# A change to a kernel

A Trainium2 kernel in raw Bass. Each change is traced through the code before it is run; then its result is given, and at the end why.

## The inputs

From the reference program:

~~~python
D_MODEL = 1024
BATCH = 1
SEQ = 256
DEPTH = 2
HEAD_DIM = 64
ROPE_THETA = 500000.0
ROPE_FRAC = 4
EPS = 1e-6
Q_BLOCK = 128
A_WIDTH = D_MODEL // 2
A_GROUPS = 4
A_GDIM = A_WIDTH // A_GROUPS
A_CHUNK = 128
B_HEADS = 8
B_QK_DIM = 32
B_V_DIM = 2 * B_QK_DIM
B_WIDTH = B_HEADS * B_V_DIM
C_WIDTH = D_MODEL // 2
C_KERNEL = 31
D_HEADS = 8
D_KV_GROUPS = 2
D_WIDTH = D_HEADS * HEAD_DIM
CMP_BLOCK = 32
CMP_STRIDE = 16
CMP_HIDDEN = 2 * HEAD_DIM
SLC_BLOCK = 64
SLC_TOPK = 16
WINDOW = 512
MEM_TOKENS = 256
M_HEADS = 4
M_WIDTH = M_HEADS * HEAD_DIM
MIX_WIDTH = A_WIDTH + B_WIDTH + M_WIDTH
EVEN_SPLITS = (A_WIDTH, A_WIDTH, A_WIDTH,
               2 * B_HEADS * B_QK_DIM, 2 * B_HEADS * B_QK_DIM, B_WIDTH, B_WIDTH,
               M_WIDTH, M_WIDTH)
ODD_SPLITS = (C_WIDTH, C_WIDTH, C_WIDTH,
              D_WIDTH, 6 * D_KV_GROUPS * HEAD_DIM, 3 * D_HEADS, D_WIDTH,
              M_WIDTH, M_WIDTH)
EVEN_IN = sum(EVEN_SPLITS)
ODD_IN = sum(ODD_SPLITS)
DEPTH_2 = 1
def setup_inputs(seed=0):
    out = dict(first_inputs(seed))
    for name, value in second_inputs(seed + 1).items():
        if name != "x":
            out[name + "_2"] = value
    return out
def setup_inputs(seed=0):
    import zlib
    import numpy as np
    out = dict(_drawn_inputs(seed))
    spreads = {}
    factors = {'mem_norm': 8.0,
     'l0_a_vnorm': 5.371,
     'l0_b_qnorm': 3.176,
     'l0_b_knorm': 3.023,
     'l0_b_lk1': 3.407,
     'l0_b_lq2': 200.0,
     'l0_b_subln': 3.843,
     'l0_m_qnorm': 8.0,
     'l0_m_knorm': 8.0,
     'l1_c_conv_b': 4.896,
     'l1_c_norm': 3.642,
     'l1_d_qnorm': 8.0,
     'l1_d_knorm': 8.0,
     'l1_d_cmp_pos_k': 21.539,
     'l1_d_cmp_pos_v': 31.072,
     'l1_m_qnorm': 8.0,
     'l1_m_knorm': 8.0,
     'norm1_w_2': 4.024,
     'merge_gate_b_2': 8.0,
     'ret_gn_w_2': 21.809,
     'lru_conv_b_2': 20.762,
     'lru_b_r_2': 49.715,
     'lru_b_i_2': 41.483,
     'norm2_w_2': 13.13,
     'ffn_conv_b_2': 19.313,
     'norm_f_w_2': 22.813}
    for name, (base, spread) in spreads.items():
        noise = np.random.default_rng([zlib.crc32(name.encode()), seed]).standard_normal(out[name].shape)
        drawn = base * np.exp(spread * noise) if base else spread * noise
        out[name] = __import__('jax').numpy.asarray(drawn.astype(out[name].dtype))
    for name, factor in factors.items():
        out[name] = (out[name] * factor).astype(out[name].dtype)
    return out
~~~

## The kernel

This version passes the check below. Parts that the changes do not touch are left out, as marked.

~~~python
from contextlib import ExitStack
import numpy as np
import concourse.bass as bass
from concourse import mybir
F32 = mybir.dt.float32
F32R = mybir.dt.float32r
I32 = mybir.dt.int32
ALU = mybir.AluOpType
ACT = mybir.ActivationFunctionType
AX_X = mybir.AxisListType.X
P = 128
S = 256
T = S // P
D = 1024
KT = D // P
CH = 512
HC = CH // 2
HALF = KT * HC
QUARTER = HALF // 2
LO_COLS = 256
# ... lines 21 to 23 left out
LEAD = 2
# ... lines 25 to 34 left out
FFN_STEPS = 6
EARLY = [("ident", P), ("causal", 3 * P), ("tril_t", P), ("cos0", 2 * 4), ("sin0", 2 * 4),
         ("mem_norm", KT), ("l0_norm", KT), ("a_vnorm", 512), ("a_bs", 4), ("a_ws_t", 512),
         ("b_qnorm", 32), ("b_knorm", 32), ("b_lq1", 32), ("b_lk1", 32), ("b_lq2", 32), ("b_lk2", 32),
         ("b_subln", 64), ("m0_qnorm", 64), ("m0_knorm", 64), ("m1_qnorm", 64), ("m1_knorm", 64),
         ("l1_norm", KT), ("cos1", 2 * 8), ("sin1", 2 * 8), ("cos_cmp", 8), ("sin_cmp", 8),
         ("cmp_mask", 2 * 16), ("cmp_valid", 2), ("conv_w", 4 * 31), ("conv_b", 4), ("c_norm", 512),
         ("d_qnorm", 64), ("d_knorm", 64), ("cmp_pos", 32), ("cmp_w2", 128), ("inv_freq", 64)]
LATE = [("norm1", KT), ("decay", RET_HEADS * 3 * P), ("ret_gn", KT), ("merge_b", 2 * KT), ("lru_conv_w", KT * 4),
        ("lru_conv_b", KT), ("lru_b_r", KT), ("lru_b_i", KT), ("lru_lambda", KT), ("norm2", KT),
        ("ffn_conv_w", 24 * 3), ("ffn_conv_b", 24), ("norm_f", D)]
def offsets(spec):
    out, at = {}, 0
    for name, width in spec:
        out[name] = (at, width)
        at += width
    return out, at
L0_FILL = ["a_v", "a_u", "a_g", "b_g"]
L1_FILL = ["c_b", "c_a", "c_g", "d_g"]
MIX_ORDER = ["gate_r0", "gate_l0", "gate_r1", "gate_l1", "lru_o0", "lru_o1", "ret_o0", "ret_o1"]
def out_halves(layer):
    return [(f"out{layer}_r", 0)] + [(f"out{layer}", c) for c in range(4)]
def both(names):
# ... lines 58 to 68 stand in the diff
        self.index = {n: i for i, n in enumerate(names)}
        self.after = {}
        assert len(self.index) == len(names)
    def slot(self, name):
        return self.index[name] % len(self.full)
    def claim(self, eng, name):
        turn = self.index[name] // len(self.full)
        if turn > 0:
            eng.wait_ge(self.free[self.slot(name)], turn)
    def arrived(self, eng, name):
        eng.wait_ge(self.full[self.slot(name)], self.index[name] // len(self.full) + 1)
    def read(self, eng, name):
        eng.wait_ge(self.free[self.slot(name)], self.index[name] // len(self.full) + 1)
    def filled(self, ins, name):
        ins.then_inc(self.full[self.slot(name)], 1)
    def freed(self, ins, name, eng):
        ins.then_inc(self.free[self.slot(name)], 1)
        self.read(eng, name)
class Milestones:
    def __init__(self, sem, names):
        self.sem, self.names, self.done = sem, names, 0
    def mark(self, ins, name, eng):
        assert self.names[self.done] == name, (self.names[self.done], name)
        self.done += 1
        ins.then_inc(self.sem, 1)
        eng.wait_ge(self.sem, self.done)
    def wait(self, eng, name):
        eng.wait_ge(self.sem, self.names.index(name) + 1)
class Chain:
    def __init__(self, eng, sem):
        self.eng, self.sem, self.count = eng, sem, 0
    def __call__(self, ins):
        self.count += 1
        ins.then_inc(self.sem, 1)
        self.eng.wait_ge(self.sem, self.count)
class Unit:
# ... lines 105 to 117 left out
    def cols(self, t, kb):
        at = self.keys[0] * t + P * kb
# ... lines 120 to 127 left out
    before = fill_after(i - 1, n) // KT if i else 0
    return range(before, fill_after(i, n) // KT)
def xpose_names():
# ... lines 131 to 137 left out
    out += [f"x2_{j}" for j in range(4)] + ["rq0", "rq1", "rk0", "rk1"] + [("ret", h) for h in range(RET_HEADS)]
    out += [f"ret_y{j}" for j in range(4)] + [f"x3_{j}" for j in range(4)]
    return out
def proj_names():
    out = []
    for b in ["kv0", "b_q", "b_k", "m_qg0", "b_v"] + L0_FILL + ["out0"] + \
# ... lines 144 to 151 stand in the diff
    return out
def build(nc, early_d, late_d, positions_d, x_d, mem_d, blocks_d, out_d):
    e_at, e_width = offsets(EARLY)
# ... lines 155 to 161 stand in the diff
        def sem(name):
            return ctx.enter_context(nc.semaphore(name))
        x = sb("x", [P, T, D])
        h_rows = sb("h_rows", [P, T, D])
        rows = sb("rows", [P, T, 4096])
        with ExitStack() as first_layers:
            h_whole, y_whole = ([first_layers.enter_context(nc.sbuf_tensor(n, [P, KT, S], F32))]
                                for n in ("h_whole", "y_whole"))
            mem_t = [first_layers.enter_context(nc.sbuf_tensor("mem_t", [P, KT, S], F32))]
            w_whole = first_layers.enter_context(nc.sbuf_tensor("w_whole", [P, WHOLE_SLOTS, HALF], F32))
# ... lines 172 to 177 stand in the diff
        attention = sb("attention", [P, 3584])
        mkv = attention[:, 0:2048].rearrange("p (l t n) -> p l t n", l=2, t=T)
        mk_t = attention[:, 2048:3072].rearrange("p (l a s) -> p l a s", l=2, a=2)
# ... lines 181 to 185 left out
        half_bias = sb("half_bias", [P, 4 * KT])
        decay_coef = sb("decay_coef", [P, 2, KT])
        lam_exp_in = sb("lam_exp_in", [P, KT])
# ... lines 189 to 217 left out
        psum = ctx.enter_context(nc.psum_tensor("psum", [P, 8, 512], F32))
        PROJ_BANK, SCORE_BANK, XPOSE_BANK = 0, 2, 5
        def E(name, rows_=P):
            at, width = e_at[name]
            return early[0:rows_, at:at + width]
        def L(name):
            at, width = l_at[name]
            return late[:, at:at + width]
        def out_tile(i):
# ... lines 227 to 247 stand in the diff
                     xpose_names())
        n_units = len(UNITS0) + len(UNITS1)
        score = Ring([sem(f"score_full{i}") for i in range(3)], [sem(f"score_free{i}") for i in range(3)],
# ... lines 251 to 255 left out
        normed = Milestones(sem("normed"), ["mem", "x0", "mk0", "q", "k", "mq0", "a_v", "y_m0", "y_a0", "y_b",
# ... lines 257 to 261 left out
        mean_ready = Milestones(sem("mean_ready"), [n for n, _ in NORMS])
        rstd_ready = Milestones(sem("rstd_ready"), [n for n, _ in NORMS])
        squares = Milestones(sem("squares"), ["mem", "x0", "x1", "x2", "x3", "final"])
        lam_dots = sem("lam_dots")
        lam_exp = sem("lam_exp")
        gate_m = Milestones(sem("gate_m"), [0, 1])
        fill_act = Milestones(sem("fill_act"), [(0, k, p) for p in range(8) for k in (("square", "tanh") if p < 4 else ("tanh",))] +
                              [(1, "tanh", p) for p in range(4, 8)])
        fill_poly = Milestones(sem("fill_poly"), [(0, p) for p in range(4)])
        ws_ready = sem("ws_ready")
        rest_done = sem("rest_done")
        x_ready = Milestones(sem("x_ready"), ["x1", "x2", "x3", "final"])
        gates_tanh = sem("gates_tanh")
        hid_tanh = Milestones(sem("hid_tanh"), ["k", "v"])
# ... lines 276 to 290 left out
        stored = sem("stored")
        def wait_half(eng, half):
# ... lines 293 to 298 stand in the diff
            return w[q // 2 % SPLIT_SLOTS][:, q % 2 * QUARTER:(q % 2 + 1) * QUARTER]
# ... lines 300 to 305 stand in the diff
        def slot_left(eng, part):
            if part > 0:
                last = max(j for j in whole_done if j % WHOLE_SLOTS == part - 1)
                eng.wait_ge(*whole_done[last])
            else:
                eng.wait_ge(*whole_done[whole_index[("kv1", 1)]])
        def out_ring(c):
            return (proj, PROJ_BANK) if c < 2 else (score, SCORE_BANK)
        def turned(eng, *names):
            for name in names:
                xpose.read(eng, name)
        def chunk_read(eng, name):
            for half in range(2):
                proj.read(eng, (name, half))
# ... lines 320 to 323 left out
        def conv_tap(f, tap):
            return E("conv_w")[:, 31 * f + tap:31 * f + tap + 1], conv_in[f][:, tap:tap + S], conv_out[:, f, :]
# ... lines 326 to 336 stand in the diff
                wait_half(pe, half)
# ... lines 338 to 343 stand in the diff
                return begun[0] if begun[0] else -LEAD
            def fill(ring, mm, name):
                ring.filled(mm, name)
                ring.after[name] = level()
# ... lines 348 to 355 left out
            def pick(pair, *at):
                return [part[at] for part in pair]
            def rows_piece(name, half, src, cols=HC):
                proj.claim(pe, (name, half))
                begin((name, half))
                w = half_view((name, half))
# ... lines 362 to 368 stand in the diff
                            ends((name, half), *full_value(proj, (name, half)))
                        if k % 2 == 1:
                            yield
            def features_piece(name, half, src):
                proj.claim(pe, (name, half))
                begin((name, half))
                w = half_view((name, half))
                for a in range(2):
# ... lines 377 to 383 stand in the diff
                        if k % 2 == 1:
                            yield
            def project(name, src, cols=(HC, HC)):
                for half in range(2):
                    for _ in rows_piece(name, half, src, cols[half]):
                        pass
            def keep_clock(ring, bank, name, n):
                ring.claim(pe, name)
                for _ in range(n):
                    nc.tensor.matmul(psum[:, bank + ring.slot(name), 0:S], ident, early[:, 0:S], start=True, stop=True)
            def turn_pair(name, tiles):
                xpose.claim(pe, name)
                bank = psum[:, XPOSE_BANK + xpose.slot(name), :]
                for j in range(2):
                    for t in range(T):
                        at = j * S + t * P
# ... lines 400 to 558 left out
            src_full.wait(pe, "cmp")
# ... lines 560 to 587 left out
            for c in range(2):
                for g in range(2):
                    at = (2 * c + g) * 64
# ... lines 591 to 634 left out
            for j in range(4):
                turn_pair(f"x2_{j}", lambda a, t: h_rows[:, t, (2 * j + a) * P:(2 * j + a + 1) * P])
            keep_clock(proj, PROJ_BANK, ("x_lru0", 0), 4)
            turned(pe, "x2_2", "x2_3")
            def project_features(name, src):
                for half in range(2):
                    for _ in features_piece(name, half, src):
                        pass
            project_features("x_lru0", h_t)
            project_features("x_lru1", h_t)
            project("r_q", h_t)
            project("r_k", h_t)
            project_features("y_lru0", h_t)
            project_features("y_lru1", h_t)
            for c, name in enumerate(("rq", "rk")):
# ... lines 650 to 656 stand in the diff
            for b in range(4):
                for c, name in enumerate("ri"):
                    use = (f"lru_{name}", b)
                    proj.claim(pe, use)
                    bank = psum[:, PROJ_BANK + proj.slot(use), :]
                    for j in range(2):
# ... lines 663 to 674 stand in the diff
            def retention_scores(h):
                i = n_units + h
                score.claim(pe, i)
# ... lines 678 to 691 left out
            for h in range(RET_HEADS):
# ... lines 693 to 695 left out
                if h == 1:
                    project("g_ret0", h_t)
            project("g_ret1", h_t)
            for name in MIX_ORDER[0:4]:
                project_features(name, h_t)
# ... lines 701 to 715 stand in the diff
                turn_pair(f"x3_{j}", lambda a, t: h_rows[:, t, (2 * j + a) * P:(2 * j + a + 1) * P])
            keep_clock(proj, PROJ_BANK, ("up_g0", 0), 4)
            turned(pe, "x3_2", "x3_3")
            def ffn_down(i):
                for h in range(2):
                    src_lo.wait(pe, f"ffn{2 * i + h}")
                    begin((f"down{i}", h))
                    w = half_view((f"down{i}", h), D)
                    for k in range(2):
                        for t in range(T):
                            for half in range(2):
                                mm = products(psum[:, 4 + 2 * t + half, :],
                                              pick(y_t, slice(None), 4 * (i % 2) + 2 * h + k, slice(t * P, (t + 1) * P)),
                                              pick(w, slice(None), k, slice(half * CH, (half + 1) * CH)),
# ... lines 730 to 732 left out
            for i in range(FFN_STEPS):
                project_features(f"up_g{i}", h_t)
                project_features(f"up_v{i}", h_t)
                if i >= 1:
                    ffn_down(i - 1)
            ffn_down(FFN_STEPS - 1)
        @block_.sync
        def _(sp):
            sp.dma_start(rows[:, :, 0:D], mem_d.rearrange("(t p) d -> p t d", p=P)).then_inc(loaded["mem"], 16)
            sp.dma_start(early[:, :], early_d).then_inc(loaded["early"], 16)
            sp.dma_start(x[:, :, :], x_d.rearrange("(t p) d -> p t d", p=P)).then_inc(loaded["x"], 16)
            sp.dma_start(positions[:, :], positions_d).then_inc(loaded["positions"], 16)
            for j in range(len(WHOLE)):
                if j >= WHOLE_SLOTS:
                    sp.wait_ge(*whole_done[j - WHOLE_SLOTS])
# ... lines 748 to 758 stand in the diff
        @block_.scalar
        def _(act):
            link = Chain(act, act_chain)
            split = [0]
            def split_to(n):
                while split[0] < min(n, len(HALVES)):
                    j = split[0]
                    if j >= SPLIT_SLOTS:
                        act.wait_ge(*half_done[j - SPLIT_SLOTS])
                    else:
                        slot_left(act, 2 * j)
                    for q in (2 * j, 2 * j + 1):
                        act.wait_ge(quarter_landed[q % RAW_SLOTS], 16 * (q // RAW_SLOTS + 1))
                        nc.scalar.activation(split_part(w_hi, q), raw[:, q % RAW_SLOTS, :],
                                             ACT.Copy).then_inc(w_hi_ready, 1)
                    split[0] += 1
            def arrive(ring, name):
                split_to(ring.after[name] + LEAD)
                ring.arrived(act, name)
            def settle(ring, name):
                split_to(ring.after[name] + LEAD)
# ... lines 780 to 785 stand in the diff
                if isinstance(gain, float):
                    ins = nc.scalar.activation(dst, bank.rearrange("p (a s) -> p a s", a=2), ACT.Copy, scale=gain)
                else:
                    for a in range(2):
                        ins = nc.scalar.activation(dst[:, a, :], bank[:, a * S:(a + 1) * S], ACT.Copy,
                                                   scale=gain[:, a:a + 1])
                src_hi.mark(ins, name, act)
            def source(name, dst, gain):
                arrive(xpose, name)
                bank = psum[:, XPOSE_BANK + xpose.slot(name), :]
                if isinstance(gain, float):
                    ins = nc.scalar.activation(dst, bank.rearrange("p (a s) -> p a s", a=2), ACT.Copy, scale=gain)
# ... lines 798 to 808 left out
            def upper(name, dst, src):
                src_full.wait(act, name)
                src_hi.mark(nc.scalar.activation(dst, src, ACT.Copy), name, act)
# ... lines 812 to 818 left out
            def copy_chunk(name, dst, cols=(HC, HC)):
                for half in range(2):
                    arrive(proj, (name, half))
                    c = slice(half * HC, half * HC + cols[half])
                    proj.freed(nc.scalar.activation(
                        dst[:, :, c], bank_of((name, half)).rearrange("p (t n) -> p t n", t=T)[:, :, 0:cols[half]],
                        ACT.Copy), (name, half), act)
# ... lines 826 to 834 left out
            def unit_evac(i, u):
# ... lines 836 to 841 left out
                nc.scalar.activation(probs_t[0:keys, i % 2, 0:n], psum[0:keys, XPOSE_BANK + xpose.slot(("unit", i)), 0:n],
                                     ACT.Copy).then_inc(probs_in, 1)
# ... lines 844 to 927 left out
            sources_hi("x2_", h_t, L("norm1"))
            def copy_features(name, c0, i0, func=ACT.Copy):
                for half in range(2):
                    arrive(proj, (name, half))
                    proj.freed(nc.scalar.activation(pair_of(c0, i0 + half),
                                                    bank_of((name, half)), func),
# ... lines 934 to 936 left out
            act.wait_ge(lam_neg_exp, 1)
            copy_features("x_lru0", 3072, 0)
# ... lines 939 to 945 stand in the diff
            for b in range(4):
                for c, name in enumerate("ri"):
                    use = (f"lru_{name}", b)
                    arrive(proj, use)
                    if name == "i" and b >= 2:
                        act.wait_ge(lru_in, b - 1)
                    for j in range(2):
                        f = 2 * b + j
                        dst = tile_of(3072, f) if name == "r" else act_tmp[:, b % 2, j * S:(j + 1) * S]
                        ins = nc.scalar.activation(dst, psum[:, PROJ_BANK + proj.slot(use), j * S:(j + 1) * S],
                                                   ACT.Tanh, scale=0.5, bias=half_bias[:, c * KT + f:c * KT + f + 1])
                    proj.freed(ins, use, act)
                for j in range(2):
                    f = 2 * b + j
                    link(nc.scalar.activation(tile_of(0, f), tile_of(3072, f), ACT.Exp,
                                              scale=decay_coef[:, 1, f:f + 1], bias=decay_coef[:, 1, f:f + 1]))
                    ins = nc.scalar.activation(tile_of(3072, f), tile_of(3072, f), ACT.Tanh,
# ... lines 963 to 975 stand in the diff
                    ins = nc.scalar.activation(h_rows[:, t, S * h:S * (h + 1)],
                                               psum[:, XPOSE_BANK + xpose.slot(("ret", h)), t * S:(t + 1) * S],
                                               ACT.Identity, accum_out=head_sums[:, t, h:h + 1])
                xpose.freed(ins, ("ret", h), act)
            for b in range(2):
                for half in range(2):
                    n = 2 * b + half
                    use = (f"g_ret{b}", half)
                    arrive(proj, use)
                    if n >= 2:
                        settle(proj, (f"g_ret{b - 1}", half))
                    nc.scalar.activation(act_tmp[:, n % 2, :], bank_of(use), ACT.Tanh, scale=0.5).then_inc(g_tanh, 1)
                    act.wait_ge(g_tanh, n + 1)
            for name in MIX_ORDER[0:4]:
                c, b = int(name[5] == "l"), int(name[6])
                if name == "gate_l0":
                    normed.wait(act, "g_ret")
                for half in range(2):
                    use = (name, half)
                    arrive(proj, use)
                    for a in range(2):
                        f = 4 * b + 2 * half + a
                        ins = nc.scalar.activation(
                            tile_of((1024, 2048)[c], f), bank_of(use)[:, a * S:(a + 1) * S], ACT.Tanh,
                            scale=0.5, bias=half_bias[:, (2 + c) * KT + f:(2 + c) * KT + f + 1])
# ... lines 1001 to 1009 stand in the diff
            sources_hi("x3_", h_t, L("norm2"))
            for i in range(FFN_STEPS):
                for half in range(2):
                    split_to(proj.after[(f"up_g{i}", half)] + LEAD)
                    act.wait_ge(conv_gate, 2 * i + half + 1)
                    part = rows[:, i % 2, 512 * half:512 * (half + 1)]
                    nc.scalar.activation(part, part, ACT.Gelu_apprx_tanh).then_inc(conv_gelu, 1)
                    act.wait_ge(conv_gelu, 2 * i + half + 1)
                for half in range(2):
                    split_to(proj.after[(f"up_v{i}", half)] + LEAD)
                    upper(f"ffn{2 * i + half}",
                          y_t[0][:, 4 * (i % 2) + 2 * half:4 * (i % 2) + 2 * half + 2, :].rearrange("p k s -> p (k s)"),
                          rows[:, i % 2, 1024 + 512 * half:1024 + 512 * (half + 1)])
            split_to(len(HALVES))
# ... lines 1024 to 1026 left out
        def _(vec):
            link = Chain(vec, vec_chain)
            V = nc.vector
            split = [0]
            def split_to(n):
                split[0] = max(split[0], min(n, len(HALVES)))
            def arrive(ring, name):
                split_to(ring.after[name] + LEAD)
                ring.arrived(vec, name)
# ... lines 1036 to 1041 left out
            def bank_of(use):
                return psum[:, PROJ_BANK + proj.slot(use), :]
            def by_tokens(ap):
                return ap.rearrange("p (t n) -> p t n", t=T)
            def source_lo(name, pair, k, gain):
                arrive(xpose, name)
                src_hi.wait(vec, name)
# ... lines 1049 to 1069 left out
            def lower(name, pair, at, src):
                src_hi.wait(vec, name)
                src_lo.mark(V.tensor_tensor(pair[1][at], src, pair[0][at].bitcast(F32), ALU.subtract), name, vec)
# ... lines 1073 to 1195 left out
            def unit_out(i, u, dst, factor, first):
# ... lines 1197 to 1203 left out
                part = dst[:, :, 64 * u.head:64 * (u.head + 1)]
# ... lines 1205 to 1265 left out
            def residual(layer):
                for c in range(4):
# ... lines 1268 to 1270 left out
                    part = x[:, :, c * HC:(c + 1) * HC]
# ... lines 1272 to 1286 left out
            for g in range(2):
                for jh in range(2):
                    at = g * S + 16 * jh
# ... lines 1290 to 1342 left out
            def piece1(p):
# ... lines 1344 to 1355 left out
                else:
                    at = 2048 if name == "c_g" else 2560
# ... lines 1358 to 1419 left out
            V.tensor_copy(lam_exp_in[:, :], scratch[:, 4 * KT:5 * KT]).then_inc(lam_neg, 1)
# ... lines 1421 to 1432 left out
            link(V.scalar_tensor_tensor(acc, acc, 2.0, scratch[:, 5 * KT:6 * KT], ALU.mult, ALU.add))
            link(V.tensor_scalar(decay_coef[:, 0, :], acc, 4.0, None, ALU.mult))
            V.tensor_scalar(decay_coef[:, 1, :], acc, -4.0, None, ALU.mult).then_inc(lru_coef, 1)
# ... lines 1436 to 1443 stand in the diff
                    for f in range(4 * b, 4 * b + 4):
                        w = L("lru_conv_w")[:, 4 * f + 3 - lag:4 * f + 4 - lag]
                        if lag == 0:
                            ins = V.tensor_scalar(xc(f), tile_of(3072, f), w, L("lru_conv_b")[:, f:f + 1],
                                                  ALU.mult, ALU.add)
                        else:
                            ins = V.scalar_tensor_tensor(xc(f)[:, lag:], tile_of(3072, f)[:, 0:S - lag], w,
                                                         xc(f)[:, lag:], ALU.mult, ALU.add)
                    if (b, lag) != (1, 3):
                        link(ins)
            src_full.mark(ins, "xc", vec)
            vec.wait_ge(sin_ready, 1)
            wide = [rows[:, j // 2, 1024 + 512 * (j % 2):1536 + 512 * (j % 2)] for j in range(4)]
# ... lines 1457 to 1463 stand in the diff
            for b in range(4):
                split_to(proj.after[("lru_i", b)] + LEAD)
                vec.wait_ge(lru_exp, b + 1)
                th = rows[:, b // 2, 3072 + 512 * (b % 2):3072 + 512 * (b % 2 + 1)]
                xin = h_rows[:, b // 2, 512 * (b % 2):512 * (b % 2 + 1)]
# ... lines 1469 to 1477 left out
            def decayed(h):
                i = n_units + h
                arrive(score, i)
                if h >= 2:
                    arrive(xpose, ("ret", h - 2))
                score.freed(V.tensor_tensor(probs_t[:, h % 2, 0:3 * P], psum[:, SCORE_BANK + score.slot(i), 0:3 * P],
# ... lines 1484 to 1489 left out
            chunk_settled("y_lru1")
            chunk_settled("y_lru0")
            for f in range(KT):
                ins = V.tensor_tensor(tile_of(3072, f), tile_of(3072, f), xc(f), ALU.mult)
            link(ins)
            for f in range(KT):
# ... lines 1496 to 1505 stand in the diff
                settle(xpose, ("ret", h))
            def retention_gate(b):
                for half in range(2):
                    n = 2 * b + half
                    use = (f"g_ret{b}", half)
                    arrive(proj, use)
                    vec.wait_ge(g_tanh, n + 1)
                    dst = rows[:, :, 2048 + 512 * b + HC * half:2048 + 512 * b + HC * (half + 1)]
                    proj.freed(V.scalar_tensor_tensor(dst, by_tokens(act_tmp[:, n % 2, :]), 1.0,
                                                      by_tokens(bank_of(use)), ALU.add, ALU.mult), use, vec)
# ... lines 1516 to 1526 left out
            normed.mark(V.tensor_tensor(h_rows[:, :, :], h_rows[:, :, :], rows[:, :, 2048:3072], ALU.mult), "g_ret", vec)
            sources_lo("ret_y", h_t, L("ret_gn"))
            for name, c0 in (("lru_o", 2048), ("ret_o", 1024)):
                for b in range(2):
                    for half in range(2):
                        use = (f"{name}{b}", half)
                        arrive(proj, use)
                        i = 2 * b + half
                        part = pair_of(c0, i)
# ... lines 1536 to 1544 stand in the diff
                    arrive(proj, use)
                    part = x[:, :, b * CH + half * HC:b * CH + (half + 1) * HC]
                    proj.freed(V.scalar_tensor_tensor(part, by_tokens(bank_of(use)), 0.5, part, ALU.mult, ALU.add),
                               use, vec)
            x_ready.mark(V.memset(lam_tmp[:, 7:8], 0.0), "x3", vec)
            norm_rows("x3", x, h_rows)
            sources_lo("x3_", h_t, L("norm2"))
            for i in range(FFN_STEPS):
                for half in range(2):
                    use = (f"up_g{i}", half)
                    arrive(proj, use)
# ... lines 1556 to 1586 left out
            vec.wait_ge(down_done, 2 * FFN_STEPS)
            for t in range(T):
                for half in range(2):
                    part = x[:, t, half * CH:(half + 1) * CH]
# ... lines 1591 to 1598 left out
        def _(pool):
            link = Chain(pool, pool_chain)
            split = [0]
            def split_to(n):
                while split[0] < min(n, len(HALVES)):
                    j = split[0]
                    for q in (2 * j, 2 * j + 1):
                        pool.wait_ge(w_hi_ready, q + 1)
                        if j < SPLIT_SLOTS:
                            slot_left(pool, 2 * j + 1)
                        lo, full, hi = split_part(w_lo, q), raw[:, q % RAW_SLOTS, :], split_part(w_hi, q)
                        for c in range(0, QUARTER, LO_COLS):
                            at = slice(c, c + LO_COLS)
                            ins = nc.gpsimd.tensor_tensor(lo[:, at], full[:, at], hi[:, at].bitcast(F32), ALU.subtract)
                        ins.then_inc(w_lo_ready, 1)
                    split[0] += 1
            link(nc.gpsimd.memset(minus_half[:, :], -0.5))
            def conv_steps():
                products_ = rope_tmp[:, :, :].rearrange("p (b a) s -> p b (a s)", b=2)
                for tap in range(31):
                    w, src, dst = conv_tap(CONV_POOL, tap)
                    part = dst if tap == 0 else products_[:, tap % 2, :]
# ... lines 1621 to 1623 left out
                    elif tap == 30:
                        nc.gpsimd.tensor_tensor(dst, dst, part, ALU.add).then_inc(conv_sums, 1)
# ... lines 1626 to 1641 left out
def layout(inputs):
# ... lines 1643 to 1695 left out
    def half(name, h):
        if name in ready:
            return ready[name][:, h * HALF:(h + 1) * HALF]
        w = blocks[name]
        if name.endswith("_r"):
            return tiles(w)
        if name.startswith("down"):
            return tiles(w[h * HC:(h + 1) * HC])
        w = w[:, h * HC:(h + 1) * HC]
        if w.shape[1] < HC:
            w = np.concatenate([w, np.zeros((D, HC - w.shape[1]), np.float32)], 1)
        return tiles(w)
    w0, w_out = f["l0_w_in"], f["l0_w_out"]
    blocks = {"kv0": f["l0_m_wkv"], "kv1": f["l1_m_wkv"], "a_u": w0[:, 0:512], "a_v": w0[:, 512:1024],
# ... lines 1710 to 1721 left out
    for n, at in (("r_q", 0), ("r_k", 512), ("r_v0", 1024), ("r_v1", 1536), ("g_ret0", 2048), ("g_ret1", 2560),
                  ("x_lru0", 3072), ("x_lru1", 3584), ("y_lru0", 4096), ("y_lru1", 4608), ("gate_r0", 5120),
                  ("gate_r1", 5632), ("gate_l0", 6144), ("gate_l1", 6656)):
        blocks[n] = w2[:, at:at + CH]
    for b in range(2):
        for n, w in (("ret_o", "w_ret_o_2"), ("lru_o", "w_lru_o_2"), ("mix_out", "w_out_2")):
            blocks[f"{n}{b}"] = f[w][0][:, b * CH:(b + 1) * CH]
    for i in range(FFN_STEPS):
        blocks[f"up_g{i}"] = f["ffn_w_up_2"][0][:, i * CH:(i + 1) * CH]
        blocks[f"up_v{i}"] = f["ffn_w_up_2"][0][:, FFN_STEPS * CH + i * CH:FFN_STEPS * CH + (i + 1) * CH]
        blocks[f"down{i}"] = f["ffn_w_down_2"][0][i * CH:(i + 1) * CH]
    lru_w = np.concatenate([f[n][0].reshape(4, 2, P, S).transpose(2, 0, 1, 3).reshape(P, -1)
                            for n in ("lru_w_r_2", "lru_w_i_2")], 1)
    ready = {"cmp_w1": cmp_w1, "lru_w": lru_w}
    for l in range(2):
# ... lines 1737 to 1743 stand in the diff
    import concourse.bacc as bacc
    from concourse.bass_utils import run_bass_kernel_spmd
    arrays = layout(inputs)
    nc = bacc.Bacc("TRN2", target_bir_lowering=False, num_devices=1)
    aps = {n: nc.dram_tensor(f"in_{n}", a.shape, mybir.dt.from_np(a.dtype), kind="ExternalInput").ap()
           for n, a in arrays.items()}
    out = nc.dram_tensor("out_x", (S, D), F32, kind="ExternalOutput").ap()
    build(nc, aps["early"], aps["late"], aps["positions"], aps["x"], aps["mem"], aps["blocks"], out)
    r = run_bass_kernel_spmd(nc, [{f"in_{n}": a for n, a in arrays.items()}], core_ids=[0])
    return r.results[0]["out_x"].reshape(1, S, D)
~~~

## The check

Each version is built for the chip and then run in the instruction-level simulator with its race detector on. The run must end, and the outputs must be finite and agree with the reference within bounds. A version can fail by a data race, a semaphore race, a deadlock, NaN or inf, wrong values, a read of memory that it has not written, or a refusal by the build. The simulator fills memory that was never written with NaN and refuses most reads of bytes that still belong to an earlier tile. The race detector takes semaphore waits and drains, with what follows from them, as order. Queue order serves between TensorE's matmuls and transposes, except in the row-tile case below; on another engine it does not order a compute instruction's write after an earlier compute instruction's read, whatever the distance. It also counts as data races, when nothing orders them, two engines on one PSUM bank and 32-partition quadrant, reads included; two matmuls from different row tiles of one tiling mode into one bank and quadrant; and two Pool instructions in which different Q7 cores both read or both write the same 16 partitions, the cores being counted from each operand's start partition. A wait on an engine's compute instruction covers its earlier compute instructions. Most reads of SBUF or PSUM bytes last written under another tensor's name are refused, padding included.

## Change 1, to the kernel above

~~~diff
--- before.py
+++ after.py
@@ -58,11 +58,15 @@
     return [(n, h) for n in names for h in range(2)]
 WHOLE = (both(["kv0", "b_q", "b_k", "m_qg0", "b_v"] + L0_FILL) + out_halves(0)
          + both(["kv1", "d_q", "dkv1", "dkv2", "cmp_w1", "m_qg1"] + L1_FILL) + out_halves(1))
-HALVES = (both(["x_lru0", "x_lru1", "r_q", "r_k", "y_lru0", "y_lru1", "lru_w", "r_v0", "r_v1", "g_ret0", "g_ret1"]
-                 + MIX_ORDER + ["mix_out0", "mix_out1"])
+HALVES = (both(["x_lru0", "x_lru1", "r_q", "r_k", "y_lru0", "y_lru1", "r_v0", "r_v1", "g_ret0", "g_ret1"]
+                 + MIX_ORDER[0:4] + ["ret_o0", "ret_o1"])
           + both([f"{n}{i}" for i in range(FFN_STEPS) for n in ("up_g", "up_v")][0:2])
           + [h for i in range(1, FFN_STEPS) for h in both([f"up_g{i}", f"up_v{i}", f"down{i - 1}"])]
           + both([f"down{FFN_STEPS - 1}"]))
+LATE_WHOLE = both(["lru_w", "lru_o0", "lru_o1", "mix_out0", "mix_out1"])
+LATE_WHOLE_SLOTS = 2
+LATE_BESIDE = {("r_q", 0): (0, 1), ("g_ret1", 0): (2, 3), ("ret_o0", 0): (4,), ("ret_o0", 1): (5,), ("ret_o1", 0): (6,),
+               ("ret_o1", 1): (7,), ("up_g0", 0): (8,), ("up_g0", 1): (9,)}
 class Ring:
     def __init__(self, full, free, names):
         self.full, self.free, self.names = full, free, names
@@ -144,8 +148,9 @@
             ["kv1", "d_q", "dkv1", "dkv2", "m_qg1"] + L1_FILL + ["out1"] + \
             ["x_lru0", "x_lru1", "r_q", "r_k", "y_lru0", "y_lru1"]:
         out += both([b])
-    out += [(f"lru_{n}", b) for b in range(4) for n in "ri"]
-    for b in ["r_v0", "r_v1", "g_ret0", "g_ret1"] + MIX_ORDER + ["mix_out0", "mix_out1"]:
+    for b in range(4):
+        out += [("lru_r", b), ("lru_i", b), (f"r_v{b // 2}", b % 2)]
+    for b in ["g_ret0", "g_ret1"] + MIX_ORDER + ["mix_out0", "mix_out1"]:
         out += both([b])
     for i in range(FFN_STEPS):
         out += both([f"up_g{i}", f"up_v{i}"])
@@ -155,7 +160,8 @@
     l_at, l_width = offsets(LATE)
     half_index = {h: i for i, h in enumerate(HALVES)}
     whole_index = {h: i for i, h in enumerate(WHOLE)}
-    half_done, whole_done = {}, {}
+    late_index = {h: i for i, h in enumerate(LATE_WHOLE)}
+    half_done, whole_done, late_done = {}, {}, {}
     with ExitStack() as ctx:
         def sb(name, shape, dt=F32):
             return ctx.enter_context(nc.sbuf_tensor(name, shape, dt))
@@ -172,6 +178,8 @@
         h_t = (sb("h_hi", [P, KT, S], F32R), sb("h_lo", [P, KT, S], F32R))
         w_parts = [sb(f"w_{n}{i}", [P, HALF], F32R) for i in range(SPLIT_SLOTS) for n in ("hi", "lo")]
         w_hi, w_lo = w_parts[0::2], w_parts[1::2]
+        with ExitStack() as block_2:
+            w_late = block_2.enter_context(nc.sbuf_tensor("w_late", [P, LATE_WHOLE_SLOTS, HALF], F32))
         y_t = (sb("y_hi", [P, KT, S], F32R), sb("y_lo", [P, KT, S], F32R))
         raw = sb("raw", [P, RAW_SLOTS, QUARTER])
         early = sb("early", [P, e_width])
@@ -227,21 +235,23 @@
             return psum[:, XPOSE_BANK + xpose.slot(("unit", i)), 0:T * 64].rearrange("p (t d) -> p t d", t=T)
         def tile_of(c0, f):
             return rows[:, f // 4, c0 + S * (f % 4):c0 + S * (f % 4 + 1)]
+        def tile_of_rows(base, f):
+            return base[:, f // 4, S * (f % 4):S * (f % 4 + 1)]
         def pair_of(c0, i):
             return rows[:, i // 2, c0 + 512 * (i % 2):c0 + 512 * (i % 2 + 1)]
         ident = E("ident")
         ws_masked = E("a_ws_t")
         loaded = {n: sem(f"{n}_loaded") for n in ("early", "mem", "x", "positions", "late")}
         quarter_landed = [sem(f"quarter_landed{i}") for i in range(RAW_SLOTS)]
+        late_landed = [sem(f"late_landed{i}") for i in range(LATE_WHOLE_SLOTS)]
         whole_landed = [sem(f"whole_landed{i}") for i in range(WHOLE_SLOTS)]
         w_hi_ready = sem("w_hi_ready")
         w_lo_ready = sem("w_lo_ready")
-        SRC = ([f"x2_{j}" for j in range(4)] + ["xc", "lru_y"] + [f"ret_y{j}" for j in range(4)]
-               + [f"mix{i}" for i in range(4)]
+        SRC = ([f"x2_{j}" for j in range(4)] + [f"ret_y{j}" for j in range(4)]
                + [f"x3_{j}" for j in range(4)] + [f"ffn{j}" for j in range(2 * FFN_STEPS)])
         src_full = Milestones(sem("src_full"), ["cmp", "xc", "lru_y"] + [f"mix{i}" for i in range(4)]
                               + [f"ffn{j}" for j in range(2 * FFN_STEPS)])
-        src_lo = Milestones(sem("src_lo"), src_full.names[1:])
+        src_lo = Milestones(sem("src_lo"), [f"ffn{j}" for j in range(2 * FFN_STEPS)])
         src_hi = Milestones(sem("src_hi"), SRC)
         proj = Ring([sem(f"proj_full{i}") for i in range(2)], [sem(f"proj_free{i}") for i in range(2)], proj_names())
         xpose = Ring([sem(f"xpose_full{i}") for i in range(3)], [sem(f"xpose_free{i}") for i in range(3)],
@@ -293,6 +303,9 @@
             if half in whole_index:
                 turn, i = divmod(whole_index[half], WHOLE_SLOTS)
                 eng.wait_ge(whole_landed[i], 32 * (turn + 1))
+            elif half in late_index:
+                turn, i = divmod(late_index[half], LATE_WHOLE_SLOTS)
+                eng.wait_ge(late_landed[i], 32 * (turn + 1))
             else:
                 eng.wait_ge(w_lo_ready, 2 * (half_index[half] + 1))
         def split_part(w, q):
@@ -300,6 +313,8 @@
         def half_view(half, cols=HC):
             if half in whole_index:
                 parts = [w_whole[:, whole_index[half] % WHOLE_SLOTS, :]]
+            elif half in late_index:
+                parts = [w_late[:, late_index[half] % LATE_WHOLE_SLOTS, :]]
             else:
                 parts = [w[half_index[half] % SPLIT_SLOTS][:, :] for w in (w_hi, w_lo)]
             return [w.rearrange("p (k n) -> p k n", n=cols) for w in parts]
@@ -326,11 +341,14 @@
         block_ = ctx.enter_context(nc.Block())
         @block_.tensor
         def _(pe):
-            begun, begun_whole = [0], [0]
+            begun, begun_whole, begun_late = [0], [0], [0]
             def begin(half):
                 if half in whole_index:
                     assert whole_index[half] == begun_whole[0]
                     begun_whole[0] += 1
+                elif half in late_index:
+                    assert late_index[half] == begun_late[0]
+                    begun_late[0] += 1
                 else:
                     assert half_index[half] == begun[0]
                     begun[0] += 1
@@ -338,6 +356,8 @@
             def ends(half, sem_, value):
                 if half in whole_index:
                     whole_done[whole_index[half]] = (sem_, value)
+                elif half in late_index:
+                    late_done[late_index[half]] = (sem_, value)
                 else:
                     half_done[half_index[half]] = (sem_, value)
             def level():
@@ -362,7 +382,7 @@
                 for t in range(T):
                     for k in range(KT):
                         mm = products(psum[:, PROJ_BANK + proj.slot((name, half)), t * HC:t * HC + cols],
-                                      pick(src, slice(None), k, slice(t * P, (t + 1) * P)),
+                                      src(k, t) if callable(src) else pick(src, slice(None), k, slice(t * P, (t + 1) * P)),
                                       pick(w, slice(None), k, slice(0, cols)), k == 0, k == KT - 1)
                         if t == T - 1 and k == KT - 1:
                             fill(proj, mm, (name, half))
@@ -377,7 +397,8 @@
                     for k in range(KT):
                         mm = products(psum[:, PROJ_BANK + proj.slot((name, half)), a * S:(a + 1) * S],
                                       pick(w, slice(None), k, slice(a * P, (a + 1) * P)),
-                                      pick(src, slice(None), k, slice(None)), k == 0, k == KT - 1)
+                                      src(k) if callable(src) else pick(src, slice(None), k, slice(None)),
+                                      k == 0, k == KT - 1)
                         if a == 1 and k == KT - 1:
                             fill(proj, mm, (name, half))
                             ends((name, half), *full_value(proj, (name, half)))
@@ -650,7 +671,7 @@
                 normed.wait(pe, name)
                 for j in range(2):
                     turn_pair(f"{name}{j}", lambda a, t: rows[:, t, c * 512 + (2 * j + a) * P:c * 512 + (2 * j + a + 1) * P])
-            src_lo.wait(pe, "xc")
+            src_full.wait(pe, "xc")
             begin(("lru_w", 0))
             begin(("lru_w", 1))
             lru_w = [[part.rearrange("p (b k) j -> p b k j", b=4) for part in half_view(("lru_w", c))] for c in range(2)]
@@ -663,12 +684,11 @@
                         for k in range(2):
                             mm = products(bank[:, j * S:(j + 1) * S],
                                           pick(lru_w[c], slice(None), b, k, slice(j * P, (j + 1) * P)),
-                                          pick(y_t, slice(None), 2 * b + k, slice(None)), k == 0, k == 1)
+                                          [tile_of_rows(h_rows, 2 * b + k)], k == 0, k == 1)
                     fill(proj, mm, use)
-                    proj.after[use] -= 1
                     ends(("lru_w", c), *full_value(proj, use))
-            project("r_v0", h_t)
-            project("r_v1", h_t)
+                for _ in rows_piece(f"r_v{b // 2}", b % 2, h_t):
+                    pass
             turned(pe, "rq0", "rq1", "rk0", "rk1")
             chunk_read(pe, "r_v0")
             chunk_read(pe, "r_v1")
@@ -701,15 +721,16 @@
             normed.wait(pe, "g_ret")
             for j in range(4):
                 turn_pair(f"ret_y{j}", lambda a, t: h_rows[:, t, (2 * j + a) * P:(2 * j + a + 1) * P])
-            src_lo.wait(pe, "lru_y")
-            project_features("lru_o0", y_t)
-            project_features("lru_o1", y_t)
+            src_full.wait(pe, "lru_y")
+            project_features("lru_o0", lambda k: [tile_of(3072, k)])
+            project_features("lru_o1", lambda k: [tile_of(3072, k)])
             turned(pe, "ret_y2", "ret_y3")
             project_features("ret_o0", h_t)
             project_features("ret_o1", h_t)
-            src_lo.wait(pe, "mix3")
-            project("mix_out0", y_t)
-            project("mix_out1", y_t)
+            src_full.wait(pe, "mix3")
+            mixed = lambda k, t: [tile_of(1024, k)[:, t * P:(t + 1) * P]]
+            project("mix_out0", mixed)
+            project("mix_out1", mixed)
             keep_clock(xpose, XPOSE_BANK, "x3_0", 10)
             normed.wait(pe, "x3")
             for j in range(4):
@@ -748,11 +769,22 @@
                 for n in range(2):
                     sp.dma_start(w_whole[:, j % WHOLE_SLOTS, n * QUARTER:(n + 1) * QUARTER],
                                  blocks_d[2 * j + n]).then_inc(whole_landed[j % WHOLE_SLOTS], 16)
+            def load_late(j):
+                if j >= LATE_WHOLE_SLOTS:
+                    sp.wait_ge(*late_done[j - LATE_WHOLE_SLOTS])
+                for n in range(2):
+                    sp.dma_start(w_late[:, j % LATE_WHOLE_SLOTS, n * QUARTER:(n + 1) * QUARTER],
+                                 blocks_d[2 * (len(WHOLE) + len(HALVES) + j) + n]
+                                 ).then_inc(late_landed[j % LATE_WHOLE_SLOTS], 16)
+            late_at = {half_index[h]: js for h, js in LATE_BESIDE.items()}
             for q in range(2 * len(HALVES)):
                 if q >= RAW_SLOTS:
                     sp.wait_ge(w_lo_ready, q - RAW_SLOTS + 1)
                 sp.dma_start(raw[:, q % RAW_SLOTS, :],
                              blocks_d[2 * len(WHOLE) + q]).then_inc(quarter_landed[q % RAW_SLOTS], 16)
+                if q % 2 == 1:
+                    for j in late_at.get(q // 2, ()):
+                        load_late(j)
             sp.wait_ge(out_ready, 1)
             sp.dma_start(out_d.rearrange("(t p) d -> p t d", p=P), h_rows[:, :, :]).then_inc(stored, 16)
             sp.wait_ge(stored, 16)
@@ -780,6 +812,8 @@
                 ring.read(act, name)
             def bank_of(use):
                 return psum[:, PROJ_BANK + proj.slot(use), :]
+            def by_tokens(ap):
+                return ap.rearrange("p (t n) -> p t n", t=T)
             def source_hi(name, dst, gain):
                 arrive(xpose, name)
                 bank = psum[:, XPOSE_BANK + xpose.slot(name), :]
@@ -939,7 +973,6 @@
             copy_features("x_lru1", 3072, 2)
             copy_chunk("r_q", rows[:, :, 0:512])
             copy_chunk("r_k", rows[:, :, 512:1024])
-            upper("xc", y_t[0][:, :, :], h_rows[:, :, :].rearrange("p t (k s) -> p (t k) s", s=S))
             copy_features("y_lru0", 2048, 0, ACT.Gelu_apprx_tanh)
             copy_features("y_lru1", 2048, 2, ACT.Gelu_apprx_tanh)
             act.wait_ge(lru_coef, 1)
@@ -963,13 +996,14 @@
                                                scale=decay_coef[:, 0, f:f + 1], bias=decay_coef[:, 0, f:f + 1])
                 ins.then_inc(lru_exp, 1)
                 act.wait_ge(lru_exp, b + 1)
-            copy_chunk("r_v0", rows[:, :, 1024:1536])
-            copy_chunk("r_v1", rows[:, :, 1536:2048])
+                use = (f"r_v{b // 2}", b % 2)
+                arrive(proj, use)
+                proj.freed(nc.scalar.activation(rows[:, :, 1024 + HC * b:1024 + HC * (b + 1)], by_tokens(bank_of(use)),
+                                                ACT.Copy), use, act)
             act.wait_ge(lru_ratio, 1)
             nc.scalar.activation(rows[:, :, 3072:4096], rows[:, :, 3072:4096], ACT.Sqrt, scale=0.25).then_inc(lru_root, 1)
             act.wait_ge(lru_root, 1)
-            upper("lru_y", y_t[0][:, :, :], h_rows[:, :, :].rearrange("p t (k s) -> p (t k) s", s=S))
-            src_lo.wait(act, "lru_y")
+            src_full.wait(act, "lru_y")
             for h in range(RET_HEADS):
                 arrive(xpose, ("ret", h))
                 for t in range(T):
@@ -1001,9 +1035,6 @@
                     proj.freed(ins, use, act)
             for j in range(4):
                 source_hi(f"ret_y{j}", h_t[0][:, 2 * j:2 * j + 2, :], L("ret_gn")[:, 2 * j:2 * j + 2])
-            for i in range(4):
-                split_to(proj.after[(f"ret_o{i // 2}", i % 2)] + LEAD)
-                upper(f"mix{i}", y_t[0][:, 2 * i:2 * i + 2, :].rearrange("p k s -> p (k s)"), pair_of(1024, i))
             split_to(proj.after[("mix_out1", 1)] + LEAD)
             x_ready.wait(act, "x3")
             square_sums("x3", x)
@@ -1436,8 +1467,6 @@
             vec.wait_ge(lru_coef, 1)
             def xc(f):
                 return h_rows[:, f // 4, S * (f % 4):S * (f % 4 + 1)]
-            all_tiles = h_rows[:, :, :].rearrange("p t (k s) -> p (t k) s", s=S)
-            every = (slice(None),) * 3
             for b in range(2):
                 chunk_settled(f"x_lru{b}")
                 for lag in range(4):
@@ -1457,7 +1486,6 @@
             for c, name in enumerate(("rq", "rk")):
                 chunk_settled("r_" + name[1])
                 normed.mark(rope(heads(rows, c * 512, 4, P), cos2[:, :], sin2[:, :], 64, wide), name, vec)
-            lower("xc", y_t, every, all_tiles)
             for c, (name, dst) in enumerate((("rq", q_t), ("rk", k_t))):
                 for j in range(2):
                     turn_in(f"{name}{j}", dst[:, 2 * j:2 * j + 2, :])
@@ -1496,10 +1524,9 @@
                 ins = V.tensor_tensor_scan(xc(f), tile_of(0, f), tile_of(3072, f), 0.0, ALU.mult, ALU.add)
             link(ins)
             for f in range(KT):
-                ins = V.tensor_tensor(xc(f), xc(f), tile_of(2048, f), ALU.mult)
+                ins = V.tensor_tensor(tile_of(3072, f), xc(f), tile_of(2048, f), ALU.mult)
             src_full.mark(ins, "lru_y", vec)
             chunk_settled("r_v1")
-            lower("lru_y", y_t, every, all_tiles)
             for h in range(2, RET_HEADS):
                 decayed(h)
             for h in range(RET_HEADS):
@@ -1536,9 +1563,6 @@
                         proj.freed(V.scalar_tensor_tensor(part, part, 1.0, bank_of(use), ALU.add, ALU.mult), use, vec)
                         if name == "ret_o":
                             src_full.mark(V.tensor_tensor(part, part, pair_of(2048, i), ALU.add), f"mix{i}", vec)
-                            src_hi.wait(vec, f"mix{i}")
-                            at = (slice(None), slice(2 * i, 2 * i + 2), slice(None))
-                            lower(f"mix{i}", y_t, at, part.rearrange("p (k s) -> p k s", k=2))
             for b in range(2):
                 for half in range(2):
                     use = (f"mix_out{b}", half)
@@ -1737,7 +1761,7 @@
         w = f[f"l{l}_w_out"]
         blocks[f"out{l}_r"], blocks[f"out{l}"] = w[D:], w[:D]
     return {"early": pack(EARLY, e), "late": pack(LATE, late),
-            "blocks": np.stack([q for h in WHOLE + HALVES for q in np.split(half(*h), 2, axis=1)]),
+            "blocks": np.stack([q for h in WHOLE + HALVES + LATE_WHOLE for q in np.split(half(*h), 2, axis=1)]),
             "x": f["x"].reshape(S, D), "mem": f["mem"].reshape(S, D),
             "positions": np.ascontiguousarray(f["positions_2"].reshape(T, P).T)}
 def kernel(**inputs):
~~~

### Trace

1. Hunks in order.
- HALVES loses lru_w, lru_o*, mix_out*. LATE_WHOLE (10 halves), LATE_WHOLE_SLOTS = 2 and LATE_BESIDE are added.
- proj_names interleaves r_v pieces with the lru uses.
- late_index and late_done are added.
- w_late [P, 2, 2048] F32 is opened and closed before y_t.
- tile_of_rows and late_landed are added; SRC and src_lo lose xc, lru_y, mix.
- wait_half, half_view, begin and ends get a late branch.
- rows_piece and features_piece accept callables.
- PE: lru reads h_rows, lru_o reads rows at 3072, mix_out reads rows at 1024, each with one F32 part.
- SP: load_late is placed inside the raw-quarter loop.
- ACT: the uppers are removed, and r_v is copied inside the b loop.
- DVE: the lowers are removed, and lru_y is written to rows at 3072.
- layout: LATE_WHOLE blocks are appended.

2. Is w_late in legal space? It takes 2 * 2048 * 4 = 16384 bytes. y_hi and y_lo take 8 * 256 * 4 = 8192 each, so they fall on the same bytes and the total does not grow. y_t is next written by `upper(f"ffn{...}")`, after `split_to(proj.after[(f"up_v{i}", half)] + LEAD)` and after up_g banks that PE fills later than mix_out1. Those reads come first.

3. Does the first late DMA meet bytes of w_whole? SP sends late 0 and 1 after q = 9, having waited for w_lo_ready >= 10 - RAW_SLOTS. RAW_SLOTS, SPLIT_SLOTS and WHOLE_SLOTS are in left-out lines, so this overlap cannot be settled.

4. Operands: products gets one weight part and one source part, both F32 from SBUF. tile_of(3072, k) is [P, 256]; `tile_of(1024, k)[:, t * P:(t + 1) * P]` is [P, 128], token columns of feature tile k, the shape `pick(y_t, ...)` gave. mix{i} lies in pair_of(1024, i), that is tiles 2i and 2i+1, which matches.

5. xc in h_rows: PE waits for src_full "xc". The scan into xc(f) follows the DVE loop with `vec.wait_ge(lru_exp, b + 1)` up to b = 3. ACT raises lru_exp to 4 only after arriving at ("lru_i", 3), so PE's reads are covered. The scan still reads tile 3072 before the product overwrites it, with `link(ins)` between them.

6. r_v copies now write rows 1024:2048 inside the loop, and `wide` there was rope scratch. PE waited for normed "rq" and "rk" before filling r_v0, and ACT arrives on that fill, so the scratch use is over.

7. Block numbers in HALVES: ten names give 0..19 (g_ret1 is 18, 19); gate_r0 20-21, gate_l0 22-23, gate_r1 24-25, gate_l1 26-27; ret_o0 28-29; ret_o1 30-31; up_g0 32-33. LATE_WHOLE: lru_w 0-1, lru_o0 2-3, lru_o1 4-5, mix_out0 6-7, mix_out1 8-9.

8. SP, first late trips: after half 18, load_late(2) and (3) wait for late_done[0] and [1], the banks of ("lru_r", 3) and ("lru_i", 3). Do those need half 19? At ("lru_i", 3), begun is 15 (0..11 and three r_v pieces), so ACT's split target is 17. Half 16 comes before the stop. No cycle here.

9. SP, middle trip: after q = 57 (half 28, ret_o0 half 0), `late_at.get(q // 2, ())` gives (4,). load_late(4) runs `sp.wait_ge(*late_done[2])`, which is the end of ("lru_o0", 0) on PE. Until then q = 58 and 59, the two quarters of half 29, are not issued.

10. Who needs half 29 before then? PE begins gate_l1 half 1 as the 28th split half, so `ring.after[name] = level()` stores 28. ACT's `arrive(proj, use)` for ("gate_l1", 1) first runs `split_to(ring.after[name] + LEAD)` = split_to(30), covering j = 28 and j = 29. For j = 29 it does `act.wait_ge(quarter_landed[q % RAW_SLOTS], 16 * (q // RAW_SLOTS + 1))` with q = 58. That ring slot reaches that count only when q = 58 itself lands. ACT therefore stops before evacuating gate_l1 half 1, whatever RAW_SLOTS is.

11. Can PE finish ("lru_o0", 0) while ACT stands there? The proj slot would allow it: two banks, and the previous user is ("gate_l1", 0), whose arrive asked only for split_to(29), so it is freed. But PE first runs `for j in range(4): turn_pair(f"ret_y{j}", ...)`. xpose has three slots, and ret_y0 and ret_y3 are three names apart, hence on one slot. `xpose.claim(pe, name)` for ret_y3 needs ret_y0 freed.

12. Who frees ret_y0? `sources_lo("ret_y", ...)` on DVE goes through source_lo, which has `src_hi.wait(vec, name)`. That mark comes from ACT's `source_hi(f"ret_y{j}", ...)`, placed after the gate loop. ACT has not left that loop. The lines between source_lo's wait and its release are left out, but the wait stands before them, and source_hi reads the same bank.

13. The circle: ACT waits for q = 58 from SP; SP waits for ("lru_o0", 0) from PE; PE waits for ret_y0's slot; that slot waits for ACT's source_hi mark. Could another engine break it? Pool waits for w_hi_ready from ACT. Nothing else issues raw quarters. Even past the gate, source_hi for ret_y0 asks split_to(28 + 2) as well, so the same cycle would return.

14. Did the earlier code have it? lru_o0 and its successors were in the raw stream itself, where SP waited only for w_lo_ready, a condition that ran with ACT's own splits. The wait on late_done[2] is the new edge.

15. Later trips: late 5, 6 and 7 wait for lru_o0 half 1 and for both halves of lru_o1. Late 8 waits for mix_out0 half 0 while ACT's split_to(34) needs half 33. PE and DVE can supply that one with the quarters already sent, since the mix uppers are gone, so it closes. These trips are never reached.

16. Weighing: the possible race in step 3 depends on unseen constants, while the circle in step 13 uses printed lines and holds on every schedule. The forecast is that the run stops with ACT, SP, PE and DVE waiting on each other around gate_l1, ret_y3 and half 29.

Verdict before the run: it deadlocks (chance of passing: 4 in 100).

### Result

The version deadlocked.

~~~text
DeadlockException: Deadlock detected!
simulate(): machine quiescent with 31 timeline(s) still parked — deadlock:
  core 0 I-3347: parked on SemWait { wait: SyncWait { sync_type: semaphore, id: 130, ant_name: Some("xpose_free2"), wait_mode: sem_ge_imm, wait_value: Some(35), wait_reg: None }, receive_overhead_ns: 29 }
  core 0 I-5518: parked on SemWait { wait: SyncWait { sync_type: semaphore, id: 121, ant_name: Some("proj_full0"), wait_mode: sem_ge_imm, wait_value: Some(39), wait_reg: None }, receive_overhead_ns: 0 }
  core 0 I-6584: parked on SemWait { wait: SyncWait { sync_type: semaphore, id: 107, ant_name: Some("quarter_landed2"), wait_mode: sem_ge_imm, wait_value: Some(240), wait_reg: None }, receive_overhead_ns: 8 }
[cut]
~~~

## Trying a fix

Step 13 found it: `quarter_landed2` at 240 is ACT's wait for q = 58 (four raw slots), `proj_full0` at 39 is SP's wait for ("lru_o0", 0), use 76, and `xpose_free2` at 35 is likely PE's claim for ret_y3. Half 29 must precede that wait.

~~~diff
--- before.py
+++ after.py
@@ -66,5 +66,5 @@
 LATE_WHOLE = both(["lru_w", "lru_o0", "lru_o1", "mix_out0", "mix_out1"])
 LATE_WHOLE_SLOTS = 2
-LATE_BESIDE = {("r_q", 0): (0, 1), ("g_ret1", 0): (2, 3), ("ret_o0", 0): (4,), ("ret_o0", 1): (5,), ("ret_o1", 0): (6,),
+LATE_BESIDE = {("r_q", 0): (0, 1), ("g_ret1", 0): (2, 3), ("ret_o0", 1): (4, 5), ("ret_o1", 0): (6,),
                ("ret_o1", 1): (7,), ("up_g0", 0): (8,), ("up_g0", 1): (9,)}
 class Ring:
~~~

What PE needs from ACT before it begins ret_o0 takes only halves through 29, and SP now issues both quarters of half 29 before waiting for lru_o0. Late 4 and 5 still precede their use in lru_o1. Late 6 and 7 wait for lru_o1, and late 8 and 9 for mix_out0, with the needed halves already sent. No space or count changes. The remaining risk is a race or wrong value that the stop hid, since the slot constants and some scratch uses are not printed. Chance of passing: 82 in 100.

The patched version passed the check.

The run confirms that sending half 29 before SP waits for ("lru_o0", 0) removes the deadlock, and that no race or wrong value was hidden behind it; the patched version was not run on a chip. The patch cures the fault and adds no wait. It gives up only the earlier issue of late 4, which now follows half 29 instead of half 28. Late 5 keeps its place, and the printed lines show no other trip that needs mending.

## Why change 1 failed

The deciding rule comes from the code: one in-order queue must not wait on work that needs its own later transfers. Before the change lru_o0 was in the raw stream, gated by `w_lo_ready` only, so SP never waited there for a PE bank. The Trainium skill's page on debugging hangs names unsatisfiable semaphore waits as a cause, so a chip would hang too.

The trace in hindsight. The forecast before the change was right, and steps 9 to 13 decided it. Step 3 was left open on hidden constants. The patched version keeps `("r_q", 0): (0, 1)`, so that load raised no race in the simulator; the chip is not settled by that. Step 4's use of one-part operands rests on the unprinted body of products; the passing run supports it. Step 15's finding that late 8 closes is borne out too, since the patched version keeps that trip.

To carry over. When a load with its own wait is inserted into an in-order DMA issue stream, check that the awaited event can occur using only transfers issued before it, counting the look-ahead (here `+ LEAD`) that other engines demand before they free a bank.
